# A change to a kernel

A Trainium2 kernel in raw Bass. Each change is traced through the code before it is run; then its result is given, and at the end why.

## The inputs

From the reference program:

~~~python
D_MODEL = 1024
BATCH = 1
SEQ = 512
DEPTH = 4
N_MIXERS = 3
EXPAND = 2
D_INNER = EXPAND * D_MODEL
POOL_WINDOWS = (2, 4, 8, 16)
N_POOL_GROUPS = len(POOL_WINDOWS)
POOL_GROUP = D_INNER // N_POOL_GROUPS
CONV_WIDTH = 3
N_HEADS = 16
QK_NOPE_DIM = 128
QK_ROPE_DIM = 64
V_HEAD_DIM = D_INNER // N_HEADS
Q_LORA_RANK = 384
KV_LORA_RANK = 256
MLA_IN_DIM = Q_LORA_RANK + KV_LORA_RANK + QK_ROPE_DIM + D_INNER
ATTN_SCALE = (QK_NOPE_DIM + QK_ROPE_DIM) ** -0.5
ROPE_BASE = 10000.0
Q_BLOCK = 128
NORM_EPS = 1e-6
MAX_POS_OFFSET = 1024
N_POOL = (DEPTH + 2) // 3
N_CONV = (DEPTH + 1) // 3
N_MLA = DEPTH // 3
DEPTH_2 = 1
HEAD_DIM = 64
SWA_HEADS = 4
SWA_KV_HEADS = 2
SWA_WINDOW = 128
SWA_BLOCK = 128
MOBA_HEADS = 4
MOBA_BLOCK = 256
MOBA_TOPK = 3
MOBA_QCHUNK = 64
DN_HEADS = 4
DN_HEAD_DIM = 128
DN_CONV = 4
DN_CHUNK = 64
D_FF = 2816
FFN_CONV = 3
NEG_INF = -1e30
SWA_Q = SWA_HEADS * HEAD_DIM
SWA_KV = SWA_KV_HEADS * HEAD_DIM
MOBA_W = MOBA_HEADS * HEAD_DIM
def setup_inputs(seed=0):
    out = dict(first_inputs(seed))
    for name, value in second_inputs(seed + 1).items():
        if name != "x":
            out[name + "_2"] = value
    return out
def setup_inputs(seed=0):
    import zlib
    import numpy as np
    out = dict(_drawn_inputs(seed))
    spreads = {}
    factors = {'mla_norm': 8.0,
     'mla_q_norm': 8.0,
     'mla_kv_norm': 8.0,
     'swa_sinks_2': 64.0,
     'ffn_conv_b_2': 3.436}
    for name, (base, spread) in spreads.items():
        noise = np.random.default_rng([zlib.crc32(name.encode()), seed]).standard_normal(out[name].shape)
        drawn = base * np.exp(spread * noise) if base else spread * noise
        out[name] = __import__('jax').numpy.asarray(drawn.astype(out[name].dtype))
    for name, factor in factors.items():
        out[name] = (out[name] * factor).astype(out[name].dtype)
    return out
~~~

## The kernel

This version passes the check below. Parts that the changes do not touch are left out, as marked.

~~~python
import concourse.bass as bass
import concourse.mybir as mybir
from contextlib import ExitStack
F32 = mybir.dt.float32
F32R = mybir.dt.float32r
I32 = mybir.dt.int32
ALU = mybir.AluOpType
ACT = mybir.ActivationFunctionType
AX = mybir.AxisListType
P = 128
S = 512
D = 1024
DI = 2048
DT = D // P
# ... lines 15 to 20 left out
SCALE = (128 + 64) ** -0.5
# ... lines 22 to 24 left out
TOGETHER = 3
GROUPED = ("pool0", "mixer", "ffn")
FIRST_HIS = (2, 2, 2, 2, 1, 1, 1, 1)
LEVELS = 6
CHUNK = 64
# ... lines 30 to 32 left out
RING = 4
BANKS = 4
# ... lines 35 to 45 left out
CONSTS = {}
# ... lines 47 to 49 left out
    CONSTS[_name] = _at
    _at += _n
NCONSTS = _at
# ... lines 53 to 69 left out
        for blk in range(4 if p == 0 else 2 if p < HEAD_PAIRS - 1 else 0):
# ... lines 71 to 75 left out
class Count:
    def __init__(self, start=0):
        self.n, self.i, self.per = start, None, 0
    def up(self, by=1):
        self.n += by
        return self.now()
    def now(self, ahead=0):
        return self.n + ahead if self.i is None else self.i * self.per + (self.n + ahead)
    def enter(self, i, per):
        self.i, self.per, self.first = i, per, self.n
    def leave(self, times):
        assert self.n == self.first + self.per, (self.n, self.first, self.per)
        self.n, self.i = self.first + self.per * times, None
# ... lines 89 to 92 left out
        self.made = 0
# ... lines 94 to 100 left out
OUT_ORDER = (0, 1, 2, 4, 5, 6, 7, 3)
# ... lines 102 to 110 stand in the diff
    pe = each("ssk") + each("ssq") + ["rowt"] + each("bb") + each("bg") + each("vt") + each("kt") + each("g1") + each("g2")
    pe += each("x1") + each("bg2")
    dve = ["ydt", "beta", "g", "cols"] + each("kf") + ["cd"] + each("kb")
# ... lines 114 to 116 left out
    act += each("edt") + each("vb") + each("kd") + each("xc") + each("egl", "eg")
    for l in range(1, LEVELS):
# ... lines 119 to 173 stand in the diff
        self.times, self.pers, self.loop = times, pers, eng.Fori(0, times)
# ... lines 175 to 191 left out
def program(nc, x_in, stream, params_in, consts_in, consts2_in, pos_in, out, phases):
    ctx = ExitStack()
    with ctx:
        def sb(name, shape, dt=F32, on=ctx):
            return on.enter_context(nc.sbuf_tensor(name, shape, dt))
        def sem(name):
            return ctx.enter_context(nc.semaphore(name))
        params = sb("params_sb", [P, NPARAMS])
        consts = sb("consts_sb", [P, NCONSTS])
        ones = sb("ones", [P, P])
        small = sb("small", [P, 16])
        gain_both = sb("gain_both", [P, DT])
        warm = sb("warm", [P, 1])
# ... lines 205 to 211 left out
        v_tok = sb("v_tok", [P, 4, 3, P], F32, late)
        late.close()
        late = ExitStack()
        probs = sb("probs", [P, 3, 2, S], F32, late)
        osq = sb("osq", [P, 2, 4, P], F32, late)
        probs_t = sb("probs_t", [P, 2, 2, S], F32, late)
# ... lines 218 to 226 left out
        w_hi = sb("w_hi", [P, RING, S], F32R)
        w_lo = sb("w_lo", [P, RING, S], F32R)
# ... lines 229 to 231 left out
        rstd = sb("rstd", [P, S])
        std = sb("std", [P, S])
# ... lines 234 to 238 left out
        r_final = prod
# ... lines 240 to 283 left out
        mixed = sb("mixed", [P, DT, S], F32, over)
        kb, decay = mixed[:, 0:4, :], mixed[:, 4:8, :]
        zc = sb("zc", [P, 4, S], F32, over)
        qf = sb("qf", [P, 4, S], F32, over)
# ... lines 288 to 290 left out
        a_kv = sb("a_kv", [P, 2, S], F32, over)
        b_v = sb("b_v", [P, 2, S], F32, over)
# ... lines 293 to 295 left out
        vf = sb("vf", [P, 4, S], F32, over)
        b_q = sb("b_q", [P, 2, S], F32, over)
        b_k = sb("b_k", [P, 2, S], F32, over)
        xt = sb("xt", [P, 4, 4, CHUNK], F32, over)
# ... lines 300 to 303 left out
        vbeta = sb("vbeta", [P, 4, 4, P], F32, over)
        kdec = sb("kdec", [P, 4, 4, P], F32, over)
        state = sb("state", [P, 4, P], F32, over)
        vnew = sb("vnew", [P, S], F32, over)
        consts2 = sb("consts2_sb", [P, NCONSTS2], F32, over)
        cpad = sb("cpad", [P, 4 + S], F32, over)
        cols = sb("cols", [P, 4, 68], F32, over)
        rc = sb("rc", [P, 16], F32, over)
# ... lines 312 to 314 left out
        absy, rn = std, raw
        bias_a = cy.rearrange("p a (h k) -> p (a h) k", k=2 * P)
        egl = sb("egl", [P, 4, 8], F32, over)
        soft = sb("soft", [P, 2, 3, 2], F32, over)
# ... lines 319 to 321 left out
        proj = ctx.enter_context(nc.psum_tensor("proj", [P, BANKS, S], F32))
        aux = ctx.enter_context(nc.psum_tensor("aux", [P, 4, S], F32))
# ... lines 324 to 328 left out
        stage_free = sem("stage_free")
        hi_done = sem("hi_done")
        slot_free = sem("slot_free")
        taken = sem("taken")
# ... lines 333 to 335 left out
        ssum_done = sem("ssum_done")
# ... lines 337 to 342 stand in the diff
        silu_done = sem("silu_done")
# ... lines 344 to 357 left out
        turned = sem("turned")
# ... lines 359 to 373 left out
        pair_scaled = sem("pair_scaled")
        gated = sem("gated")
        x_scaled = sem("x_scaled")
        mix_pe, mix_dve, mix_act = sem("mix_pe"), sem("mix_dve"), sem("mix_act")
        PE_STEP, DVE_STEP, ACT_STEP = (Steps(names) for names in mixer_steps())
        def banks(i):
            return proj[:, i, :] if i < BANKS else aux[:, i - BANKS, :]
        def blocks_of(ap):
            return ap.rearrange("p (b k) -> p b k", k=P)
        def level(l):
            return consts2[:, l * CHUNK:l * CHUNK + CHUNK].unsqueeze(1).broadcast_to([P, 4, CHUNK])
        def head_bank(h, i):
            return (aux if i == 0 else proj)[:, h, :]
        def compact(ap):
            return ap[:, 0:4 * CHUNK].rearrange("p (b k) -> p b k", k=CHUNK)
# ... lines 389 to 392 left out
        def within_of(h):
            return compact(kf[:, h, :])
        def pair_of(k):
            tl, qb = k // 4, k % 4
# ... lines 397 to 403 stand in the diff
            w = pair_of(k)[3]
            return bias_a[:, head, 2 * P - w:] if k < 8 else bias_b[:, head, 4 * P - w:]
        block = ctx.enter_context(nc.Block())
        def par(name, f):
            at = f + PARAMS[name]
            return params[:, bass.ds(at, 1)]
        def con(name, n=1, at=0):
            return consts[:, CONSTS[name] + at:CONSTS[name] + at + n]
# ... lines 412 to 436 left out
        MAXIMUM, BIAS, SUM, INVERSE = range(4)
# ... lines 438 to 466 left out
        def _(pool):
# ... lines 468 to 486 left out
            for p in range(HEAD_PAIRS):
# ... lines 488 to 496 left out
                for i in range(n[2]):
                    lo(0, n[0] + n[1] + i, first)
# ... lines 499 to 512 stand in the diff
                                       zc[:, :, blk * P:blk * P + P], ALU.mult).then_inc(gated, 1)
            lo_units(n, units - n)
        @block.tensor
        def _(pe):
            unit, tile = Count(), Count()
            al = Count()
            squares = Count()
            def products(bank, blocks, rhs, first_wait=None, hold=False):
# ... lines 521 to 545 left out
            def of_mixed(k):
                return act_h[:, OUT_ORDER[k], :], act_l[:, OUT_ORDER[k], :]
# ... lines 548 to 651 left out
                def turn(p, qb):
                    for h in (1, 0):
                        pe.wait_ge(probs2_done if h else probs_done, 4 * p + qb + 1)
                        for kb in range(qb + 1):
                            keys = slice(kb * P, kb * P + P)
                            mm = pe.transpose(score_banks(qb, S)[:, h, keys], pr[:, qb % 2, h, keys], con("ident", P))
                    mm.then_inc(turned, 1)
                def values(p, qb):
                    pe.wait_ge(pt_done, 4 * p + qb + 1)
                    if qb == 0:
                        pe.wait_ge(v_taken, 4 * (p // 2) + 4)
                        if p:
                            pe.wait_ge(og_done, 2 * p)
                        else:
                            pe.wait_ge(taken, tile.now() + BANKS)
                    for h in range(2):
                        of_head = slice((2 * (p % 2) + h) * P, (2 * (p % 2) + h) * P + P)
                        for kb in range(qb + 1):
                            mm = pe.matmul(proj[:, h, qb * P:qb * P + P], v_heads[:, p // 2 % 2, kb, of_head],
                                           pt[:, qb % 2, h, kb * P:kb * P + P], start=(kb == 0), stop=(kb == qb))
                    mm.then_inc(pv_done, 1)
# ... lines 673 to 742 left out
            def made(ins, name):
                ins.then_inc(mix_pe, 1)
                PE_STEP.next(name)
# ... lines 746 to 820 left out
            def inverse():
# ... lines 822 to 827 left out
                for l in range(1, LEVELS):
                    for h in HEADS:
                        if l == 1:
                            pe.wait_ge(mix_act, ACT_STEP["xc", h])
                            pe.wait_ge(mix_dve, DVE_STEP["qd", h])
                        else:
                            pe.wait_ge(mix_dve, DVE_STEP[f"xt{l - 1}", h])
                        made(per_chunk(h, 1, chunk_of(e_mat, h), chunk_of(x_mat, h)), (f"y{l}", h))
                    for h in HEADS:
                        pe.wait_ge(mix_act, ACT_STEP[f"yc{l}", h])
                        mm = per_chunk(h, 0, chunk_of(y_mat, h), chunk_of(xt, h))
# ... lines 839 to 855 stand in the diff
                    part = slice(64 * t, 64 * t + 64)
                    q, keys = (a_q[part, tl, :], a_kv[part, 0, :]) if tl < 2 else (b_q[part, tl - 2, :], b_k[part, tl - 2, :])
                    mm = pe.matmul(pair_scores(k)[:, t, :], q[:, qb * P:qb * P + P], keys[:, first:first + w],
# ... lines 859 to 875 stand in the diff
                toks = slice(c * CHUNK, c * CHUNK + CHUNK)
                if c:
# ... lines 878 to 907 stand in the diff
                if k < 0:
                    return
                tl, qb, first, w = pair_of(k)
                pe.wait_ge(mix_act, max(ACT_STEP["pc", k], ACT_STEP["oc", outputs_read]))
                if k:
                    pe.wait_ge(mix_act, ACT_STEP["mc", k - 1])
# ... lines 914 to 920 stand in the diff
                made(mm, ("pv", k))
            def output_sums(n, last_value):
                pe.wait_ge(mix_act, ACT_STEP["osq", n])
                if last_value >= 0:
# ... lines 925 to 980 stand in the diff
                    first_wait(k)
                    hi, lo = tiles_of(k)
                    for t in range(TOGETHER):
                        b = k * TOGETHER + t
                        if b % 4 == 0:
                            pe.wait_ge(stage_free, unit.now(1 + RING))
                        o, slot, cols = proj[:, (tile.n + t) % BANKS, :], unit.n % RING, slice(b % 4 * P, b % 4 * P + P)
# ... lines 988 to 997 left out
            for n, ph in enumerate(phases):
                if ph.startswith("pool"):
                    project_in(IT)
                    with Rolled(pe, 4, {unit: 12, tile: 8}) as g:
                        for t in range(4):
                            products(tile.n % BANKS, 8, of_x)
                        for t in range(4):
                            products(tile.n % BANKS, 4, lambda c: (act_h[:, g * 4 + (4 + c), :], act_l[:, g * 4 + (4 + c), :]),
                                     (lambda c: pe.wait_ge(al_done, al.n + IT)) if t == 0 else None)
# ... lines 1007 to 1012 left out
                if ph == "mla":
                    latent_attention()
                    al.up(IT)
# ... lines 1016 to 1025 stand in the diff
                    project_out(FT, 6, al.n)
                    al.up(FT)
# ... lines 1028 to 1030 left out
                    side_by_side[0] = phases[n + 1] in GROUPED
                    two_sums[0] = two_norms(n)
# ... lines 1033 to 1038 stand in the diff
                    u = unit.n
                    pair = (u // 2) % 2
# ... lines 1041 to 1043 left out
                    act.wait_ge(loaded[pair], value)
                    act.wait_ge(slot_free, unit.now(1))
                    act.activation(w_hi[:, u % RING, :], w_stage[:, u % RING, :], ACT.Copy).then_inc(hi_done, 1)
# ... lines 1047 to 1058 left out
            def operand_hi(f, gain, twice=False):
                act.activation(xh[:, f, :], x[:, f, :], ACT.Identity,
                               scale=gain_both[:, bass.ds(f, 1)] if twice else par(gain, f)).then_inc(xh_done, 1)
                hs.up()
# ... lines 1063 to 1079 stand in the diff
                        his(per_tile)
                        act.wait_ge(taken, tile.up() + BANKS)
                        residual_tile(i * 4 + t, gain, twice)
                deviation(ahead, twice)
            def grouped_out_tiles_of_y():
                for t in range(DT):
                    his(2 * TOGETHER if t == 0 else 2 if t >= TOGETHER else 0)
                    act.wait_ge(slot_free, unit.now())
# ... lines 1088 to 1195 left out
            def hybrid_mixer():
                act.dma_start(consts2[:, :], consts2_in).then_inc(consts2_loaded, 16)
                ins, convs = Count(), Count()
                def made(i, name):
                    i.then_inc(mix_act, 1)
                    act.wait_ge(mix_act, ACT_STEP.next(name))
# ... lines 1202 to 1280 left out
                for l in range(1, LEVELS):
# ... lines 1282 to 1284 left out
                    if l == 1:
                        act.wait_ge(consts2_loaded, 16)
                        act.wait_ge(mix_dve, DVE_STEP["e1", 3])
                    for i in range(2 * l - 2, 2 * l) if l <= BIASES // 2 else ():
# ... lines 1289 to 1291 left out
                            to, dist, slope = bias_b[:, i - 4, :], consts2[:, CONSTS2["dist"]:CONSTS2["dist"] + 4 * P], SLOPES_MOBA[i - 4]
# ... lines 1293 to 1305 stand in the diff
                    if k >= 2:
                        act.wait_ge(pair_scaled, k - 1)
                    for t in range(2):
                        e = act.activation(probs[:, k % 3, t, 0:w], pair_scores(k)[:, t, :], ACT.Exp, scale=-1.0,
                                           bias=soft[:, k % 2, 0, t:t + 1], accum_out=soft[:, k % 2, 1, t:t + 1])
                    if tl < 2:
                        for t in range(2):
                            sink = PARAMS["sinks"] + 2 * tl + t
                            e = act.activation(soft[:, k % 2, 2, t:t + 1], params[:, sink:sink + 1], ACT.Exp,
# ... lines 1315 to 1359 stand in the diff
                valued(PAIRS - 2)
                valued(PAIRS - 1)
                for k in range(4, DT):
                    act.wait_ge(mix_dve, DVE_STEP["on", k - 4])
# ... lines 1364 to 1442 left out
        def _(dve):
            unit, tile, step = Count(), Count(), Count()
            sqs, hs, stds, prods, als, silus, gates, xs = (Count() for _ in range(8))
            def link(ins):
                ins.then_inc(dve_step, 1)
                dve.wait_ge(dve_step, step.up())
# ... lines 1449 to 1469 left out
            def deviation(twice=False):
                if twice:
                    dve.scalar_tensor_tensor(ssum_gain[:, :], ssum[:, :], EPS, ssum_gain[:, :],
# ... lines 1473 to 1479 stand in the diff
                    return
                stds.up()
# ... lines 1482 to 1488 stand in the diff
                    link(dve.tensor_tensor(gain_both[:, :], params[:, PARAMS["final_norm"]:PARAMS["final_norm"] + DT],
# ... lines 1490 to 1663 left out
            def hybrid_mixer():
# ... lines 1665 to 1683 left out
                def made(ins, name):
                    ins.then_inc(mix_dve, 1)
                    dve.wait_ge(mix_dve, DVE_STEP.next(name))
# ... lines 1687 to 1725 left out
                made(dve.tensor_copy(cols[:, :, :], head_bank(0, 0)[:, 0:4 * 68].rearrange("p (b k) -> p b k", k=68)), "cols")
# ... lines 1727 to 1774 left out
                for l in range(1, LEVELS):
                    if l < LEVELS - 1:
                        for h in HEADS:
                            dve.wait_ge(mix_pe, PE_STEP[f"y{l}", h])
                            made(dve.tensor_tensor(e_mat[:, h, :, :], lower_of(h), level(l + 1), ALU.mult), (f"e{l + 1}", h))
                    for h in HEADS:
                        dve.wait_ge(mix_pe, PE_STEP[f"p{l}", h])
                        if l < LEVELS - 1:
                            link(dve.tensor_tensor(x_mat[:, h, :, :], x_mat[:, h, :, :], compact(head_bank(h, 1)),
                                                   ALU.subtract))
# ... lines 1785 to 1791 stand in the diff
                    if k < 8:
                        link(dve.tensor_tensor(sums, sums, soft[:, k % 2, 2, :], ALU.add))
                    made(dve.reciprocal(sums, sums), ("rs", k))
                def maxima(k):
                    tl, w = k // 4, pair_of(k)[3]
                    dve.wait_ge(mix_pe, PE_STEP["s", k])
                    for t, head in enumerate(pair_heads(tl)):
                        scores = pair_scores(k)[:, t, :]
                        ins = dve.tensor_tensor_reduce(scores, scores, bias_of(k, head), -1.0,
                                                       less_sinks[:, 2 * tl + t:2 * tl + t + 1] if tl < 2 else 3e38,
                                                       ALU.add, ALU.min, soft[:, k % 2, 0, t:t + 1])
                    made(ins, ("mx", k))
                def lo_of_mixed(k):
                    als.up()
                    dve.wait_ge(ah_done, als.now())
                    dve.tensor_tensor(act_l[:, k, :], mixed[:, k, :], act_h[:, k, :].bitcast(F32),
                                      ALU.subtract).then_inc(al_done, 1)
                def scaled_x(f):
# ... lines 1810 to 1848 stand in the diff
                lo_of_mixed(7)
                lo_of_mixed(3)
            dve.memset(ssum[:, :], 0.0).then_inc(taken, BANKS)
            dve.memset(std[:, :], 0.0).then_inc(slot_free, RING)
            dve.wait_ge(taken, BANKS)
            dve.wait_ge(slot_free, RING)
            dve.memset(rstd[:, :], 0.0).then_inc(ready, 1)
# ... lines 1856 to 1948 left out
    def tile(w, cols, pad=None):
# ... lines 1950 to 2057 left out
    consts = np.zeros((P, NCONSTS), np.float32)
# ... lines 2059 to 2073 left out
    pc, cc = p % CHUNK, np.arange(CHUNK)[None, :]
# ... lines 2075 to 2102 left out
~~~

## The check

Each version is built for the chip and then run in the instruction-level simulator with its race detector on. The run must end, and the outputs must be finite and agree with the reference within bounds. A version can fail by a data race, a semaphore race, a deadlock, NaN or inf, wrong values, a read of memory that it has not written, or a refusal by the build. The simulator fills memory that was never written with NaN and refuses most reads of bytes that still belong to an earlier tile.

## Change 1, to the kernel above

~~~diff
--- before.py
+++ after.py
@@ -102,9 +102,9 @@
 BIASES = 8
 HEADS = range(4)
 CHUNKS = S // CHUNK
-PAIRS = 16
-SLOTS = ((0, 1), (2, 3), (4, 5), (6, 7), (8, 9), (10, 11), (12,), (13,))
-AFTER_STEPS = (14, 15)
+PAIRS = 2 * CHUNKS
+EARLY_OUT = 3
+SPARE_BANK = 0
 def mixer_steps():
     def each(*names):
         return [(n, h) for h in HEADS for n in names]
@@ -119,55 +119,40 @@
         pe += each(f"y{l}") + each(f"p{l}")
         dve += (each(f"e{l + 1}") if l < LEVELS - 1 else []) + each(f"xt{l}")
         act += each(f"yc{l}") + ([("fill", 2 * l - 2), ("fill", 2 * l - 1)] if l <= BIASES // 2 else [])
-    pe += each("wt")
-    act += each("nw")
-    for blk in range(4):
-        pe += [("av", blk)]
-        act += [("avc", blk)]
-    dve += ["rf"]
-    def scaled(k):
-        dve.append(("rs", k))
-    def maximum(k):
-        dve.append(("mx", k))
+    pe += [("s", 0)] + each("wh") + each("wt") + each("u") + [("s", 1), ("av", 0), ("av", 1), ("o", 0), ("su", 0), ("av", 2), ("av", 3)]
+    act += each("nw") + [("avc", 0), ("avc", 1), ("ex", 0), ("oc", 0), ("avc", 2), ("avc", 3), ("ex", 1)]
+    dve += [("mx", 0)] + each("uc") + [("mx", 1), ("st", 0), ("rs", 0)]
     def turned(k):
-        if k >= 0:
-            pe.append(("t", k))
-            act.append(("pc", k))
+        pe.append(("t", k))
+        act.append(("pc", k))
     def valued(k):
         if k >= 0:
             pe.append(("pv", k))
             act.append(("mc", k))
-    for c, slots in enumerate(SLOTS):
-        a, b = slots[0], slots[-1]
-        pe += [("s", a), ("nv", c)] + ([("s", b)] if b > a else [])
-        act += [("vn", c), ("ex", a)]
+    for c in range(1, CHUNKS):
+        a, b = 2 * c, 2 * c + 1
+        pe += [("s", a), ("nv", c), ("s", b)]
+        act += [("ex", a)]
         turned(a - 2)
         pe += [("o", c)] + ([("su", c)] if c < CHUNKS - 1 else [])
-        act += [("oc", c)] + ([("osq", c // 2)] if c % 2 else []) + ([("ex", b)] if b > a else [])
+        act += [("oc", c)] + ([("osq", c // 2)] if c % 2 else []) + [("ex", b)]
         valued(a - 3)
-        if b > a:
-            turned(b - 2)
-        if c % 2:
-            pe += [("osum", c // 2)]
-        if b > a:
-            valued(b - 3)
-        dve += ([("rs", a - 1)] if a else []) + [("mx", a)] + ([("rs", a), ("mx", b)] if b > a else [])
-        dve += [("st", c)] if c < CHUNKS - 1 else []
-    for k in AFTER_STEPS:
-        pe.append(("s", k))
-        act.append(("ex", k))
-        dve += [("rs", k - 1), ("mx", k)]
-        turned(k - 2)
-        valued(k - 3)
+        turned(b - 2)
+        if c % 2 == 0:
+            pe += [("osum", c // 2 - 1)]
+        valued(b - 3)
+        dve += [("rs", a - 1), ("vn", c), ("mx", a), ("mx", b)] + ([("st", c)] if c < CHUNKS - 1 else []) + [("rs", a)]
+    pe += [("osum", CHUNKS // 2 - 1)]
     act += ["osqrt"]
-    dve += [("rs", PAIRS - 1), "orc", "orn"] + each("on")
     turned(PAIRS - 2)
     valued(PAIRS - 3)
+    turned(PAIRS - 1)
     pe += ["ornt"]
-    turned(PAIRS - 1)
     valued(PAIRS - 2)
-    pe += each("ob")
+    pe += [("ob", 0), ("ob", 1)]
     valued(PAIRS - 1)
+    pe += [("ob", 2), ("ob", 3)]
+    dve += [("rs", PAIRS - 1), "scaled", "orc", "orn"] + each("on")
     return pe, dve, act
 class Rolled:
     def __init__(self, eng, times, pers):
@@ -337,6 +322,7 @@
         stat_done = sem("stat_done")
         both_done = sem("both_done")
         std_done = sem("std_done")
+        log_done = sem("log_done")
         prod_done = sem("prod_done")
         ah_done = sem("ah_done")
         al_done = sem("al_done")
@@ -397,7 +383,11 @@
             first = max(qb - 1, 0) if tl < 2 else 0
             return tl, qb, first * P, (qb + 1 - first) * P
         def pair_scores(k):
-            return aux[:, 2 * (k % 2):2 * (k % 2) + 2, 0:pair_of(k)[3]]
+            return proj[:, 2 * (k % 2):2 * (k % 2) + 2, 0:pair_of(k)[3]]
+        def norm_bank(h):
+            return proj[:, SPARE_BANK, :] if h == 1 else aux[:, h, :]
+        def update_bank(h):
+            return proj[:, 2 + h, :] if h < 2 else aux[:, h - 2, :]
         def pair_heads(tl):
             return (tl, tl + 2) if tl < 2 else (2 * tl - 4, 2 * tl - 3)
         def bias_of(k, head):
@@ -499,14 +489,14 @@
                 first += sum(n)
             n = n_units(phases[:phases.index("mixer") + 1]) - RING - 2 * DT + RING
             lo_units(first, n - first)
-            for k in range(PAIRS):
+            for k in range(PAIRS - 1):
                 w = pair_of(k)[3]
                 pool.wait_ge(mix_dve, DVE_STEP["rs", k])
                 for t in range(2):
                     ins = pool.tensor_scalar(probs[:, k % 3, t, 0:w], probs[:, k % 3, t, 0:w], soft[:, k % 2, 1, t:t + 1],
                                              None, ALU.mult)
                 ins.then_inc(pair_scaled, 1)
-                if k % 4 == 3 and k < 15 or k == 13:
+                if k % 4 == 3 or k == PAIRS - 2:
                     blk = min(k // 4, 3)
                     pool.wait_ge(mix_act, ACT_STEP["osq", blk])
                     pool.tensor_tensor(mixed[:, 4:8, blk * P:blk * P + P], mixed[:, 4:8, blk * P:blk * P + P],
@@ -839,17 +829,35 @@
                         if l < LEVELS - 1:
                             mm = per_chunk(h, 1, chunk_of(xt, h), chunk_of(y_mat, h))
                         made(mm, (f"p{l}", h))
-                for h in HEADS:
-                    pe.wait_ge(mix_dve, DVE_STEP[f"xt{LEVELS - 1}", h])
+                attend(0)
+                for half in range(2):
+                    for first in (0, 2):
+                        pair = ((first, CHUNK * half), (first + 1, CHUNK - CHUNK * half))
+                        for h, r in pair:
+                            if half:
+                                pe.wait_ge(mix_pe, PE_STEP["wh", first + 1])
+                            else:
+                                pe.wait_ge(mix_dve, DVE_STEP[f"xt{LEVELS - 1}", h])
+                        for blk in range(4):
+                            for h, r in pair:
+                                mm = pe.matmul(head_bank(h, 0)[:, blk * P + r:blk * P + r + CHUNK],
+                                               blocks_of(vf[:, h, :])[r:r + CHUNK, blk, :], xt[r:r + CHUNK, h, blk, :],
+                                               start=True, stop=True)
+                                if blk == 3:
+                                    made(mm, ("wt" if half else "wh", h))
+                for h in HEADS:
+                    if h >= 2:
+                        pe.wait_ge(mix_act, ACT_STEP["nw", h - 2])
                     for blk in range(4):
-                        for i in range(2):
-                            r = CHUNK * i
-                            mm = pe.matmul(compact(head_bank(h, i))[:, blk, :], blocks_of(vf[:, h, :])[r:r + CHUNK, blk, :],
-                                           xt[r:r + CHUNK, h, blk, :], start=True, stop=True)
-                    made(mm, ("wt", h))
+                        for r in (0, CHUNK):
+                            mm = pe.matmul(update_bank(h)[r:r + CHUNK, blk * P:blk * P + P], xt[r:r + CHUNK, h, blk, :],
+                                           vbeta[r:r + CHUNK, h, blk, :], start=True, stop=True)
+                    made(mm, ("u", h))
             def attend(k):
                 _, qb, first, w = pair_of(k)
                 tl = k // 4
+                if k == 1:
+                    pe.wait_ge(mix_dve, DVE_STEP["uc", 1])
                 if k >= 2:
                     pe.wait_ge(mix_act, ACT_STEP["ex", k - 2])
                 for t in range(2):
@@ -859,17 +867,12 @@
                                    start=True, stop=True)
                 made(mm, ("s", k))
             def new_values(c):
-                blk, r = c // 2, CHUNK * (c % 2)
+                r = CHUNK * (c % 2)
                 toks = slice(c * CHUNK, c * CHUNK + CHUNK)
-                if c:
-                    pe.wait_ge(mix_dve, DVE_STEP["st", c - 1])
-                for h in HEADS:
-                    o = banks(0)[r:r + CHUNK, h * P:h * P + P]
-                    mm = pe.matmul(o, xt[r:r + CHUNK, h, blk, :], vbeta[r:r + CHUNK, h, blk, :], start=(h == 0), stop=(c == 0),
-                                   skip_group_check=True)
-                    if c:
-                        mm = pe.matmul(o, vf[:, h, toks], state[:, h, :], start=False, stop=True,
-                                       skip_group_check=True)
+                pe.wait_ge(mix_dve, DVE_STEP["st", c - 1])
+                for h in HEADS:
+                    mm = pe.matmul(aux[r:r + CHUNK, 0, h * P:h * P + P], vf[:, h, toks], state[:, h, :],
+                                   start=(h == 0), stop=True, skip_group_check=True)
                 made(mm, ("nv", c))
             def output_and_update(c, last_value):
                 blk, r = c // 2, CHUNK * (c % 2)
@@ -878,30 +881,40 @@
                     pe.wait_ge(mix_act, ACT_STEP["oc", c - 1] if last_value < 0 else
                                max(ACT_STEP["oc", c - 1], ACT_STEP["mc", last_value]))
                     for h in HEADS:
-                        pe.matmul(banks(1)[:, h * CHUNK:h * CHUNK + CHUNK], state[:, h, :], qf[:, h, toks],
+                        pe.matmul(aux[:, 1, h * CHUNK:h * CHUNK + CHUNK], state[:, h, :], qf[:, h, toks],
                                   start=(h == 0), stop=False, skip_group_check=True)
-                pe.wait_ge(mix_act, ACT_STEP["vn", c])
-                for h in HEADS:
-                    mm = pe.matmul(banks(1)[:, h * CHUNK:h * CHUNK + CHUNK], vnew[r:r + CHUNK, h * P:h * P + P],
-                                   within_of(h)[r:r + CHUNK, blk, :],
+                    pe.wait_ge(mix_dve, DVE_STEP["vn", c])
+                else:
+                    pe.wait_ge(mix_dve, DVE_STEP["uc", 3])
+                def values_of(h):
+                    return vnew[r:r + CHUNK, h * P:h * P + P] if c else vbeta[0:CHUNK, h, 0, :]
+                for h in HEADS:
+                    mm = pe.matmul(aux[:, 1, h * CHUNK:h * CHUNK + CHUNK], values_of(h), within_of(h)[r:r + CHUNK, blk, :],
                                    start=(c == 0 and h == 0), stop=True, skip_group_check=True)
                 made(mm, ("o", c))
                 if c < CHUNKS - 1:
                     for h in HEADS:
-                        mm = pe.matmul(banks(0)[:, h * P:h * P + P], kdec[r:r + CHUNK, h, blk, :],
-                                       vnew[r:r + CHUNK, h * P:h * P + P], start=(h == 0), stop=True,
-                                       skip_group_check=True)
+                        mm = pe.matmul(aux[:, 0, h * P:h * P + P], kdec[r:r + CHUNK, h, blk, :], values_of(h),
+                                       start=(h == 0), stop=True, skip_group_check=True)
                     made(mm, ("su", c))
+            def turn_values_in(blk):
+                if blk < 2:
+                    pe.wait_ge(mix_act, ACT_STEP["nw", 2 + blk])
+                else:
+                    pe.wait_ge(mix_act, ACT_STEP["avc", blk - 2])
+                for i, v in enumerate((a_kv[:, 1, :], b_v[:, 0, :], b_v[:, 1, :])):
+                    mm = pe.transpose(aux[:, 2 + blk % 2, i * P:i * P + P], v[:, blk * P:blk * P + P], con("ident", P))
+                made(mm, ("av", blk))
             def turn(k):
-                if k < 0:
-                    return
                 w = pair_of(k)[3]
-                if k:
-                    pe.wait_ge(mix_act, ACT_STEP["pc", k - 1])
-                pe.wait_ge(pair_scaled, k + 1)
+                pe.wait_ge(mix_act, ACT_STEP["pc", k - 1] if k else ACT_STEP["avc", 3])
+                if k < PAIRS - 1:
+                    pe.wait_ge(pair_scaled, k + 1)
+                else:
+                    pe.wait_ge(mix_dve, DVE_STEP["scaled"])
                 for t in range(2):
                     for kb_ in range(w // P):
-                        mm = pe.transpose(banks(2 + t)[:, kb_ * P:kb_ * P + P],
+                        mm = pe.transpose(aux[:, 2 + t, kb_ * P:kb_ * P + P],
                                           probs[:, k % 3, t, kb_ * P:kb_ * P + P], con("ident", P))
                 made(mm, ("t", k))
             def values(k, outputs_read):
@@ -914,7 +927,7 @@
                 for kb_ in range(w // P):
                     for t, head in enumerate(pair_heads(tl)):
                         at = 64 * t if tl < 2 else P + 64 * head
-                        mm = pe.matmul(banks(1)[64 * t:64 * t + 64, 2 * P:3 * P],
+                        mm = pe.matmul(aux[64 * t:64 * t + 64, 1, 2 * P:3 * P],
                                        v_tok[:, first // P + kb_, at // P, at % P:at % P + 64],
                                        probs_t[:, k % 2, t, kb_ * P:kb_ * P + P],
                                        start=(kb_ == 0), stop=(kb_ == w // P - 1), skip_group_check=True)
@@ -925,56 +938,76 @@
                     pe.wait_ge(mix_act, ACT_STEP["mc", last_value])
                 for h in HEADS:
                     col = 3 * P + 4 * n + h
-                    mm = pe.matmul(banks(1)[:, col:col + 1], osq[:, n % 2, h, :], ones[:, 0:1],
+                    mm = pe.matmul(aux[:, 1, col:col + 1], osq[:, n % 2, h, :], ones[:, 0:1],
                                    start=True, stop=True, skip_group_check=True)
                 made(mm, ("osum", n))
             def hybrid_mixer():
                 project_in(14)
                 delta_products()
                 inverse()
-                pe.wait_ge(mix_act, ACT_STEP["nw", 3])
-                for blk in range(4):
-                    if blk >= 2:
-                        pe.wait_ge(mix_act, ACT_STEP["avc", blk - 2])
-                    for i, v in enumerate((a_kv[:, 1, :], b_v[:, 0, :], b_v[:, 1, :])):
-                        mm = pe.transpose(banks(2 + blk % 2)[:, i * P:i * P + P], v[:, blk * P:blk * P + P], con("ident", P))
-                    made(mm, ("av", blk))
-                for c, slots in enumerate(SLOTS):
-                    a, b = slots[0], slots[-1]
+                attend(1)
+                turn_values_in(0)
+                turn_values_in(1)
+                output_and_update(0, -1)
+                turn_values_in(2)
+                turn_values_in(3)
+                for c in range(1, CHUNKS):
+                    a, b = 2 * c, 2 * c + 1
                     attend(a)
                     new_values(c)
-                    if b > a:
-                        attend(b)
-                    if a == 2:
-                        pe.wait_ge(mix_act, ACT_STEP["avc", 3])
+                    attend(b)
                     turn(a - 2)
                     output_and_update(c, a - 4)
                     values(a - 3, c)
-                    if b > a:
-                        turn(b - 2)
-                    if c % 2:
-                        output_sums(c // 2, a - 3)
-                    if b > a:
-                        values(b - 3, c)
-                for k in AFTER_STEPS:
-                    attend(k)
-                    turn(k - 2)
-                    values(k - 3, CHUNKS - 1)
+                    turn(b - 2)
+                    if c % 2 == 0:
+                        output_sums(c // 2 - 1, a - 3)
+                    values(b - 3, c)
+                output_sums(CHUNKS // 2 - 1, PAIRS - 4)
+                pe.wait_ge(mix_act, ACT_STEP["ex", PAIRS - 1])
+                assert (tile.n + TOGETHER) % BANKS == SPARE_BANK
+                pe.wait_ge(taken, tile.now(TOGETHER))
+                out_products(0)
                 turn(PAIRS - 2)
-                pe.wait_ge(mix_act, ACT_STEP["osqrt"])
+                out_products(1)
                 values(PAIRS - 3, CHUNKS - 1)
+                turn(PAIRS - 1)
                 pe.wait_ge(mix_dve, DVE_STEP["orc"])
                 for blk in range(4):
-                    mm = pe.transpose(banks(0)[0:4, blk * P:blk * P + P], rc[:, blk * 4:blk * 4 + 4], con("ident", P))
+                    mm = pe.transpose(aux[0:4, 0, blk * P:blk * P + P], rc[:, blk * 4:blk * 4 + 4], con("ident", P))
                 made(mm, "ornt")
-                turn(PAIRS - 1)
+                out_products(2)
                 values(PAIRS - 2, CHUNKS - 1)
                 pe.wait_ge(mix_dve, DVE_STEP["orn"])
-                for h in HEADS:
-                    made(pe.matmul(banks(4 + h), consts[0:4, CONSTS["ident"] + h:CONSTS["ident"] + h + 1]
-                                   .broadcast_to([4, P]), rn[0:4, :], start=True, stop=True), ("ob", h))
+                norm_rows(0)
+                norm_rows(1)
                 values(PAIRS - 1, CHUNKS - 1)
-                pe.wait_ge(mix_act, ACT_STEP["mc", PAIRS - 1])
+                norm_rows(2)
+                norm_rows(3)
+                for k in range(EARLY_OUT, DT):
+                    out_products(k)
+                tile.up(TOGETHER)
+                pe.wait_ge(mix_dve, DVE_STEP["on", 1])
+                for t in range(DT - TOGETHER):
+                    products(tile.n % BANKS, DT, of_mixed)
+                al.up(DT)
+            def norm_rows(h):
+                made(pe.matmul(norm_bank(h), consts[0:4, CONSTS["ident"] + h:CONSTS["ident"] + h + 1]
+                               .broadcast_to([4, P]), rn[0:4, :], start=True, stop=True), ("ob", h))
+            def out_products(k):
+                pe.wait_ge(al_done, al.n + k + 1)
+                hi, lo = of_mixed(k)
+                for t in range(TOGETHER):
+                    b = k * TOGETHER + t
+                    if b % 4 == 0:
+                        pe.wait_ge(stage_free, unit.now(1 + RING))
+                    o, slot, cols = proj[:, (tile.n + t) % BANKS, :], unit.n % RING, slice(b % 4 * P, b % 4 * P + P)
+                    pe.matmul(o, w_hi[:, slot, cols], hi, start=(k == 0), stop=False)
+                    pe.matmul(o, w_hi[:, slot, cols], lo, start=False, stop=False)
+                    mm = pe.matmul(o, w_lo[:, slot, cols], hi, start=False, stop=(k == DT - 1))
+                    if b % 4 == 3:
+                        mm.then_inc(slot_free, 1)
+                        unit.up()
             def together(tiles_of, first_wait, ks):
                 pe.wait_ge(taken, tile.now(TOGETHER))
                 for k in range(ks):
@@ -1016,10 +1049,6 @@
                 if ph == "mixer":
                     hybrid_mixer()
                     two_sums[0] = False
-                    together(of_mixed, lambda k: pe.wait_ge(al_done, al.n + k + 1), DT)
-                    for t in range(DT - TOGETHER):
-                        products(tile.n % BANKS, DT, of_mixed)
-                    al.up(DT)
                     stats()
                 if ph == "ffn":
                     project_in(2 * FT)
@@ -1033,6 +1062,7 @@
         @block.scalar
         def _(act):
             unit, tile = Count(), Count()
+            logs = Count()
             sqs, hs, stds, als, prods, silus, gates, xs = (Count() for _ in range(8))
             def his(n):
                 for _ in range(n):
@@ -1063,17 +1093,24 @@
             def deviation(ahead, twice=False):
                 if ahead:
                     his(4)
+                act.activation(warm[:, :], ones[:, 0:1], ACT.Ln)
                 if twice:
                     stds.up()
                     act.wait_ge(stat_done, stds.n)
-                    act.activation(std[:, :], aux[:, 1, :], ACT.Sqrt, bias=con("eps2"), scale=1.0 / D).then_inc(std_done, 1)
+                    act.activation(std[:, :], aux[:, 1, :], ACT.Ln, bias=con("eps2"), scale=1.0 / D).then_inc(log_done, 1)
+                    act.wait_ge(log_done, logs.up())
+                    act.activation(rstd[:, :], std[:, :], ACT.Exp, scale=-0.5).then_inc(std_done, 1)
                     stds.up()
                     act.wait_ge(stat_done, stds.n)
-                    act.activation(r_final[:, :], aux[:, 0, :], ACT.Sqrt, bias=con("eps"), scale=1.0 / D).then_inc(std_done, 1)
+                    act.activation(r_final[:, :], aux[:, 0, :], ACT.Ln, bias=con("eps"), scale=1.0 / D).then_inc(log_done, 1)
+                    act.wait_ge(log_done, logs.up())
+                    act.activation(r_final[:, :], r_final[:, :], ACT.Exp, scale=-0.5).then_inc(std_done, 1)
                     return
                 stds.up()
                 act.wait_ge(stat_done, stds.n)
-                act.activation(std[:, :], aux[:, 0, :], ACT.Sqrt, bias=con("eps"), scale=1.0 / D).then_inc(std_done, 1)
+                act.activation(std[:, :], aux[:, 0, :], ACT.Ln, bias=con("eps"), scale=1.0 / D).then_inc(log_done, 1)
+                act.wait_ge(log_done, logs.up())
+                act.activation(rstd[:, :], std[:, :], ACT.Exp, scale=-0.5).then_inc(std_done, 1)
             def out_tiles(per_tile, gain, ahead, twice):
                 with Rolled(act, DT // 4, {unit: 4 * per_tile, tile: 4, sqs: 8 if twice else 4, hs: 4 if gain else 0}) as i:
                     for t in range(4):
@@ -1293,13 +1330,10 @@
                         made(act.activation(to, dist, ACT.Copy, scale=-slope), ("fill", i))
                 for h in HEADS:
                     act.wait_ge(mix_pe, PE_STEP["wt", h])
-                    for i in range(2):
-                        ins = act.activation(vf[:, h, :].rearrange("p (b r k) -> p b r k", r=2, k=CHUNK)[:, :, i, :],
-                                             compact(head_bank(h, i)), ACT.Copy, scale=-1.0)
-                    made(ins, ("nw", h))
-                for blk in range(4):
+                    made(act.activation(vf[:, h, :], head_bank(h, 0), ACT.Copy, scale=-1.0), ("nw", h))
+                def values_in(blk):
                     act.wait_ge(mix_pe, PE_STEP["av", blk])
-                    made(act.activation(v_tok[:, blk, :, :], blocks_of(banks(2 + blk % 2)[:, 0:3 * P]), ACT.Copy), ("avc", blk))
+                    made(act.activation(v_tok[:, blk, :, :], blocks_of(aux[:, 2 + blk % 2, 0:3 * P]), ACT.Copy), ("avc", blk))
                 def exponentials(k):
                     tl, w = k // 4, pair_of(k)[3]
                     act.wait_ge(mix_dve, DVE_STEP["mx", k])
@@ -1315,45 +1349,44 @@
                                                bias=soft[:, k % 2, 0, t:t + 1])
                     made(e, ("ex", k))
                 def turned(k):
-                    if k >= 0:
-                        w = pair_of(k)[3]
-                        act.wait_ge(mix_pe, PE_STEP["t", k])
-                        made(act.activation(probs_t[:, k % 2, :, 0:w], proj[:, 2:4, 0:w], ACT.Copy), ("pc", k))
+                    w = pair_of(k)[3]
+                    act.wait_ge(mix_pe, PE_STEP["t", k])
+                    made(act.activation(probs_t[:, k % 2, :, 0:w], aux[:, 2:4, 0:w], ACT.Copy), ("pc", k))
+                def outputs_in(c):
+                    act.wait_ge(mix_pe, PE_STEP["o", c])
+                    made(act.activation(mixed[:, 4:8, c * CHUNK:c * CHUNK + CHUNK],
+                                        aux[:, 1, 0:4 * CHUNK].rearrange("p (h k) -> p h k", k=CHUNK), ACT.Copy), ("oc", c))
                 def valued(k):
                     if k < 0:
                         return
                     tl, qb = k // 4, k % 4
                     act.wait_ge(mix_pe, PE_STEP["pv", k])
-                    made(act.activation(mixed[:, tl, qb * P:qb * P + P], banks(1)[:, 2 * P:3 * P], ACT.Copy), ("mc", k))
+                    made(act.activation(mixed[:, tl, qb * P:qb * P + P], aux[:, 1, 2 * P:3 * P], ACT.Copy), ("mc", k))
                     if qb == 3 and tl < 3:
                         hi_of_mixed(tl)
                 def hi_of_mixed(k):
                     act.activation(act_h[:, k, :], mixed[:, k, :], ACT.Copy).then_inc(ah_done, 1)
-                for c, slots in enumerate(SLOTS):
-                    a, b = slots[0], slots[-1]
-                    r = CHUNK * (c % 2)
-                    act.wait_ge(mix_pe, PE_STEP["nv", c])
-                    made(act.activation(vnew[r:r + CHUNK, :], banks(0)[r:r + CHUNK, :], ACT.Copy), ("vn", c))
+                values_in(0)
+                values_in(1)
+                exponentials(0)
+                outputs_in(0)
+                values_in(2)
+                values_in(3)
+                exponentials(1)
+                for c in range(1, CHUNKS):
+                    a, b = 2 * c, 2 * c + 1
                     exponentials(a)
                     turned(a - 2)
-                    act.wait_ge(mix_pe, PE_STEP["o", c])
-                    made(act.activation(mixed[:, 4:8, c * CHUNK:c * CHUNK + CHUNK],
-                                        banks(1)[:, 0:4 * CHUNK].rearrange("p (h k) -> p h k", k=CHUNK), ACT.Copy), ("oc", c))
+                    outputs_in(c)
                     if c % 2:
                         toks = slice(c // 2 * P, c // 2 * P + P)
                         made(act.activation(osq[:, c // 2 % 2, :, :], mixed[:, 4:8, toks], ACT.Square), ("osq", c // 2))
-                    if b > a:
-                        exponentials(b)
+                    exponentials(b)
                     valued(a - 3)
-                    if b > a:
-                        turned(b - 2)
-                        valued(b - 3)
-                for k in AFTER_STEPS:
-                    exponentials(k)
-                    turned(k - 2)
-                    valued(k - 3)
+                    turned(b - 2)
+                    valued(b - 3)
                 act.wait_ge(mix_pe, PE_STEP["osum", 3])
-                made(act.activation(rc[:, :], banks(1)[:, 3 * P:3 * P + 16], ACT.Sqrt, bias=con("eps"), scale=1.0 / P), "osqrt")
+                made(act.activation(rc[:, :], aux[:, 1, 3 * P:3 * P + 16], ACT.Sqrt, bias=con("eps"), scale=1.0 / P), "osqrt")
                 turned(PAIRS - 2)
                 valued(PAIRS - 3)
                 turned(PAIRS - 1)
@@ -1473,7 +1506,6 @@
                                              ALU.mult, ALU.add).then_inc(both_done, 1)
                     stds.up()
                     dve.wait_ge(std_done, stds.n)
-                    link(dve.reciprocal(rstd[:, :], std[:, :]))
                     stds.up()
                     dve.wait_ge(stat_done, stds.n)
                     link(dve.memset(ssum[:, :], 0.0))
@@ -1482,7 +1514,6 @@
                 dve.wait_ge(stat_done, stds.n)
                 link(dve.memset(ssum[:, :], 0.0))
                 dve.wait_ge(std_done, stds.n)
-                link(dve.reciprocal(rstd[:, :], std[:, :]))
             def out_tiles(per_tile, gain, twice):
                 if twice:
                     link(dve.memset(ssum_gain[:, :], 0.0))
@@ -1785,7 +1816,6 @@
                         made(dve.tensor_tensor(xt[:, h, :, :], xt[:, h, :, :], compact(head_bank(h, 0)),
                                                ALU.subtract), (f"xt{l}", h))
                 dve.wait_ge(std_done, stds.n)
-                made(dve.reciprocal(r_final[:, :], r_final[:, :]), "rf")
                 def scale_of(k):
                     sums = soft[:, k % 2, 1, :]
                     dve.wait_ge(mix_act, ACT_STEP["ex", k])
@@ -1810,39 +1840,52 @@
                     dve.scalar_tensor_tensor(x[:, f, :], x[:, f, :], par("final_norm", f), r_final[:, :],
                                              ALU.mult, ALU.mult).then_inc(x_scaled, 1)
                 dve.wait_ge(mix_act, ACT_STEP["fill", BIASES - 1])
-                for c, slots in enumerate(SLOTS):
-                    a, b = slots[0], slots[-1]
-                    if a:
-                        scale_of(a - 1)
+                def update_state(c):
+                    dve.wait_ge(mix_pe, PE_STEP["su", c])
+                    for h in HEADS:
+                        if c:
+                            ins = dve.scalar_tensor_tensor(state[:, h, :], state[:, h, :], egl[:, h, c:c + 1],
+                                                           aux[:, 0, h * P:h * P + P], ALU.mult, ALU.add)
+                        else:
+                            ins = dve.tensor_copy(state[:, h, :], aux[:, 0, h * P:h * P + P])
+                    made(ins, ("st", c))
+                maxima(0)
+                for h in HEADS:
+                    dve.wait_ge(mix_pe, PE_STEP["u", h])
+                    made(dve.tensor_copy(vbeta[:, h, :, :], blocks_of(update_bank(h))), ("uc", h))
+                maxima(1)
+                update_state(0)
+                scale_of(0)
+                scaled_x(0)
+                for c in range(1, CHUNKS):
+                    a, b = 2 * c, 2 * c + 1
+                    r = CHUNK * (c % 2)
+                    scale_of(a - 1)
+                    dve.wait_ge(mix_pe, PE_STEP["nv", c])
+                    made(dve.tensor_tensor(blocks_of(vnew[r:r + CHUNK, :]), blocks_of(aux[r:r + CHUNK, 0, :]),
+                                           vbeta[r:r + CHUNK, :, c // 2, :], ALU.add), ("vn", c))
                     maxima(a)
-                    if b > a:
-                        scale_of(a)
-                        maxima(b)
+                    maxima(b)
+                    if c < CHUNKS - 1:
+                        update_state(c)
+                    scale_of(a)
                     scaled_x(c)
-                    if c < CHUNKS - 1:
-                        dve.wait_ge(mix_pe, PE_STEP["su", c])
-                        for h in HEADS:
-                            if c:
-                                ins = dve.scalar_tensor_tensor(state[:, h, :], state[:, h, :], egl[:, h, c:c + 1],
-                                                               banks(0)[:, h * P:h * P + P], ALU.mult, ALU.add)
-                            else:
-                                ins = dve.tensor_copy(state[:, h, :], banks(0)[:, h * P:h * P + P])
-                        made(ins, ("st", c))
                     if c in (4, 6):
                         lo_of_mixed((c - 4) // 2)
-                for k in AFTER_STEPS:
-                    scale_of(k - 1)
-                    maxima(k)
                 scale_of(PAIRS - 1)
+                for t in range(2):
+                    ins = dve.tensor_scalar(probs[:, (PAIRS - 1) % 3, t, :], probs[:, (PAIRS - 1) % 3, t, :],
+                                            soft[:, (PAIRS - 1) % 2, 1, t:t + 1], None, ALU.mult)
+                made(ins, "scaled")
                 lo_of_mixed(2)
                 dve.wait_ge(mix_act, ACT_STEP["osqrt"])
                 made(dve.reciprocal(rc[:, :], rc[:, :]), "orc")
                 dve.wait_ge(mix_pe, PE_STEP["ornt"])
-                made(dve.tensor_copy(rn[0:4, :], banks(0)[0:4, :]), "orn")
+                made(dve.tensor_copy(rn[0:4, :], aux[0:4, 0, :]), "orn")
                 dve.wait_ge(gated, 4)
                 for h in HEADS:
                     dve.wait_ge(mix_pe, PE_STEP["ob", h])
-                    made(dve.scalar_tensor_tensor(mixed[:, 4 + h, :], mixed[:, 4 + h, :], par("dn_norm", 0), banks(4 + h),
+                    made(dve.scalar_tensor_tensor(mixed[:, 4 + h, :], mixed[:, 4 + h, :], par("dn_norm", 0), norm_bank(h),
                                                   ALU.mult, ALU.mult), ("on", h))
                     if h:
                         lo_of_mixed(3 + h)
~~~

### Trace

1. Hunks in order.
- Step tables: PAIRS = 16, two pairs per chunk; new names wh, u, uc, scaled; "rf" and the old loops go.
- log_done added.
- pair_scores moves to proj 0-3; norm_bank and update_bank are new.
- Pool: pairs 0..14 only; the last gate is at k = 14.
- PE: wh/wt written in halves, u products, av transposes split, new_values reduced, turn and values in aux 1-3, out_products interleaved, the `osqrt` wait removed.
- ACT: Ln/Exp replaces Sqrt for rstd; evacuations are reordered.
- DVE: reciprocals removed; uc, vn and "scaled" added.

2. Do the step tables match the code? PE head: s0, wh0-3, wt0-3, u0-3, s1, av0, av1, o0, su0, av2, av3, as issued. Middle c=4: s8, nv4, s9, t6, o4, su4, pv5, t7, osum1, pv6, the same in both. Tail: osum3, t14, pv13, t15, ornt, pv14, ob0, ob1, pv15, ob2, ob3, equal. The ACT tail is osqrt, pc14, mc13, pc15, mc14, mc15, and the DVE tail is rs15, scaled, orc, orn, on. All agree.

3. wh/wt: do two row tiles meet in one bank? Half 0 puts head 0 rows 0-63 in aux0 and head 1 rows 64-127 in aux1. Half 1 swaps them, after `pe.wait_ge(mix_pe, PE_STEP["wh", first + 1])`. The xt5 wait frees aux of each head first. Layout blk*128+r+k is what `vf[:, h, toks]` reads. Closed.

4. u banks. Heads 0 and 1 use proj 2,3, whose y5 was read before p5 (wait on yc5). Heads 2 and 3 use aux 0,1 after nw0 and nw1. The r=0 and r=64 products occupy different quadrants, and the measured collision is per bank × quadrant. uc overwrites vbeta only after u of that head. attend(1) in proj 2,3 waits uc1; o0 in aux1 and su0 in aux0 wait uc3. av0 and av1 wait nw2 and nw3. Closed.

5. Values: vn = nv + vbeta[r:r+64, :, c//2, :] is the old accumulated sum. For c=0 `values_of` reads vbeta[0:64, h, 0, :], filled by uc. start only on h=0 clears the bits, so the other columns overwrite. The o bank accumulates state then within products, with nothing between except the vn wait. Closed.

6. Rings, c=1: attend(2) waits ex0, attend(3) waits ex1. ex3 reuses probs slot 0 after ACT has waited t0. ex2 reuses soft[0] after pair_scaled 1. Middle c=5: pc8 reuses probs_t[0] after mc6; osq2 reuses slot 0 after o5, later on PE than osum0. Last c=7: ex15 needs pair_scaled 14, which pool reaches from rs13. No cycle appears.

7. Pool stops at k=14, and pair 15 is scaled on DVE over 512 columns, which is its full width. turn(15) waits "scaled", turn(14) waits pair_scaled 15. The gate at k=14 waits osq3 and gives the fourth `gated`. No hang here.

8. out_products(0..2) need units 0-2 of a ring of four. Their hi and lo conversion on ACT and pool falls partly in lines left out, so no fault can be shown. The assert puts the three tiles in banks 1-3; tile.n also depends on lines left out. ex15 on ACT follows ex14, so proj 0-3 are free of scores. norm_bank(1) is proj 0, and the later products wait on1.

9. Norm change: rstd is written by ACT Exp, after log_done, and std_done comes from that Exp. DVE waits std_done before use. Earlier readers of rstd precede the statistics that PE's stat_done reports. r_final gets the same treatment, so "rf" is not needed. exp's measured 165 ULP is small.

10. Bank aux1 is shared by o (columns 0-255), pv (256-383) and osum (384-399). The PSUM page of the Trainium skill says two engines in one bank × quadrant collide even at disjoint columns, so each engine change here needs an edge. In the loop: o waits oc and mc; values waits `max(ACT_STEP["pc", k], ACT_STEP["oc", outputs_read])` and mc k-1; output_sums waits osq and mc. c=2 gives osum0 after mc1 and pv2 after mc1. Ordered.

11. The tail, same bank. ACT: pc13, mc12, then `act.activation(rc[:, :], aux[:, 1, 3 * P:3 * P + 16], ACT.Sqrt, ...)` as osqrt, then pc14, mc13. PE: osum3, out_products(0), turn(14), out_products(1), values(13). The old `pe.wait_ge(mix_act, ACT_STEP["osqrt"])` in front of values(13) is removed. Does something replace it?
 - values(13) waits pc13, oc7 and mc12. The highest is mc12, exactly one step below osqrt.
 - turn(14) waits pc13 and pair_scaled 15; pool's pair 14 rests on rs14.
 - out_products(0) and (1) wait al_done for lo0 and lo1, made by DVE at c=4 and c=6, plus taken and stage_free. None of the printed waits carries osqrt.
 - pc14 and mc13 follow osqrt, but only turn(15) and values(14) wait for them.
 So pv13, a write into all four quadrants of aux1, can run while ACT reads aux1. The bytes differ, the bank and quadrants do not.

12. Could program distance order them? Eighteen matmuls and a transposition stand between, so ACT will usually have finished, but nothing orders it. ornt in aux0 waits orc, which follows osqrt, yet it is issued after pv13. The gap stays open.

13. Other tail accesses: ob0 in aux0 waits orn; ob2 and ob3 in aux2,3 follow pc15 through values(15); ob1 in proj0 follows ex14. These close.

14. Forecast: arithmetic, step order and dependencies hold together in the printed lines. The one finding is the unordered PE write of pv13 against ACT's osqrt read in bank aux1, a PSUM bank conflict. It is possible rather than certain in time, but a detector that follows ordering by bank meets it. The remaining doubt is whether disjoint columns are reported.

Verdict before the run: it fails with a data race (chance of passing: 36 in 100).

### Result

The version failed with a data race.

~~~text
PsumBankConflict: PSUM bank conflict (core 0): PE WRITE(aux) and the earlier Activation READ(aux) both use PSUM bank 5, partitions 0-31, and nothing orders them: the earlier instruction is Activation instruction #1184 and engine PE is only synchronized with Activation instructions through #1183.
Prior Instruction I-10075 : ACT Activation wait:S[mix_pe]>=166 out=[dt.float32@rc_set:[[16, 128], [1, 16]]] in=[dt.float32@aux_set+896:[[2048, 128], [1, 16]], dt.float32@consts_sb_set+452:[[454, 128], [1, 1]], 0.0078125, 0] func=ActivationFunctionType.Sqrt  update:S[mix_act]++1
Current Instruction I-6371 :  PE Matmult wait:S[mix_act]>=141 out=[dt.float32@aux_set+768:[[2048, 64], [1, 128]]] in=[dt.float32@probs_t_set+1024:[[2048, 128], [1, 128]], dt.float32@v_tok_set+256:[[1536, 128], [1, 64]]] start_tensor_calc=True stop_tensor_calc=False tile_size=(128, 64) tile_position=(0, 0) 
~~~

## Trying a fix

Step 11 found this fault. I-10075, Activation #1184, is `osqrt`; I-6371 is the first matmul of `values(13)`. Its `mix_act>=141` is the `mc12` wait and reaches only #1183. The repair restores the `osqrt` wait before that call.

~~~diff
--- before.py
+++ after.py
@@ -971,4 +971,5 @@
                 turn(PAIRS - 2)
                 out_products(1)
+                pe.wait_ge(mix_act, ACT_STEP["osqrt"])
                 values(PAIRS - 3, CHUNKS - 1)
                 turn(PAIRS - 1)
~~~

The wait puts `pv13` and every later write of aux bank 1 after the `osqrt` read. It cannot close a cycle: `osqrt` needs only `osum3`, issued earlier on PE, and ACT steps before it. No step count changes. The risk left is a later fault that the first one hid, in the reordered tail or in the Ln and Exp norm, whose neighbouring lines are partly left out. Chance of passing: 80 in 100.

The patched version passed the check.

The pass confirms that the missing `osqrt` order was the only fault the check found; the patched version was not run on a chip. The patch cures the fault and keeps the rest of the reordering. No other printed place needs the same wait. The new tail and the Ln and Exp norm were not tested alone.

## Why change 1 failed

The deciding rule is the bank rule of the Trainium skill's page "PSUM — Partial Sum Buffer": different engines conflict by bank and quadrant, not by bytes. Before the change, `pe.wait_ge(mix_act, ACT_STEP["osqrt"])` stood in front of `values(PAIRS - 3, CHUNKS - 1)` and protected it.

A chip could be harmed too. That page reports TensorE writes against ScalarE reads in one bank and quadrant, disjoint columns included, as `PSUM_COLLISION` when they overlap in time. It adds that colliding readers mostly get wrong data, with fewer wrong elements for smaller reads. Whether they overlap here is not run.

The trace in hindsight. The forecast before the first run was right, and step 11 decided it. Step 12 miscounts: "Eighteen matmuls and a transposition". The two `out_products` calls do give 18 matmuls (2 × 3 × 3), but `turn(14)` has width 384, so it issues 2 × 3 = 6 transposes. Steps 8 and 9 rested partly on left-out lines: the ring conversions and the other readers of `rstd`. The message settles the doubt about disjoint columns, since it goes by bank and partitions. The pass of the patched version supports the closures for this simulator and these inputs only.

To carry over. When a reordering deletes a wait before a PE write to PSUM, check each other engine's last access, read or write, to that bank in the quadrants written, whatever its columns, against the highest step that the remaining waits reach. A wait one step short leaves that access unordered.
